# A change to a kernel

A Trainium2 kernel in raw Bass for eight cores. Each change is traced through the code before it is run; then its result is given, and at the end why.

## The inputs

From the reference program:

~~~python
D_MODEL = 1024
BATCH = 8
SEQ = 2048
DEPTH = 1
GRID_W = 64
CTX_LEN = 256
D_POOL = 1024
POOL_GROUPS = 4
POOL_WINDOWS = (2, 4, 8, 16)
POOL_GW = D_POOL // POOL_GROUPS
D_LRU = 1024
LRU_BLOCKS = 8
LRU_BW = D_LRU // LRU_BLOCKS
LRU_CONV_W = 4
LRU_C = 8.0
D_FF = 3 * D_MODEL
FFN_CONV_W = 3
N_MOD = 6
EPS = 1e-6
D_IN = D_POOL + 2 * D_LRU + 2 * D_MODEL
SPLITS = (D_POOL, D_POOL + D_LRU, D_POOL + 2 * D_LRU, D_POOL + 2 * D_LRU + D_MODEL)
def setup_inputs(seed: int = 0) -> dict:
    key = jax.random.key(seed)
    ks = jax.random.split(key, 32)
    f32 = jnp.float32
    def nrm(k, shape, scale):
        return jax.random.normal(k, shape, f32) * scale
    p_lam = jax.random.uniform(ks[19], (DEPTH, 2, D_LRU), f32, 0.9, 0.999)
    return {
        'x': nrm(ks[0], (BATCH, SEQ, D_MODEL), 1.0),
        'c': nrm(ks[1], (BATCH, D_MODEL), 1.0),
        'ctx': nrm(ks[2], (BATCH, CTX_LEN, D_MODEL), 1.0),
        'c_ctx': nrm(ks[3], (D_MODEL,), 1.0),
        'w_mod': nrm(ks[4], (DEPTH, D_MODEL, N_MOD * D_MODEL), D_MODEL ** -0.5),
        'b_mod': nrm(ks[5], (DEPTH, N_MOD * D_MODEL), 0.01),
        'g_pre_mix': 1.0 + nrm(ks[6], (DEPTH, D_MODEL), 0.05),
        'g_post_mix': 1.0 + nrm(ks[7], (DEPTH, D_MODEL), 0.05),
        'g_pre_ffn': 1.0 + nrm(ks[8], (DEPTH, D_MODEL), 0.05),
        'g_post_ffn': 1.0 + nrm(ks[9], (DEPTH, D_MODEL), 0.05),
        'w_in': nrm(ks[10], (DEPTH, D_MODEL, D_IN), D_MODEL ** -0.5),
        'pool_w': nrm(ks[11], (DEPTH, POOL_GROUPS, POOL_GW, POOL_GW), POOL_GW ** -0.5),
        'pool_scale': 1.0 + nrm(ks[12], (DEPTH, D_POOL), 0.1),
        'lru_conv_w': nrm(ks[13], (DEPTH, LRU_CONV_W, D_LRU), LRU_CONV_W ** -0.5),
        'lru_conv_b': nrm(ks[14], (DEPTH, D_LRU), 0.01),
        'lru_wa': nrm(ks[15], (DEPTH, 2, LRU_BLOCKS, LRU_BW, LRU_BW), LRU_BW ** -0.5),
        'lru_ba': nrm(ks[16], (DEPTH, 2, D_LRU), 0.01),
        'lru_wx': nrm(ks[17], (DEPTH, 2, LRU_BLOCKS, LRU_BW, LRU_BW), LRU_BW ** -0.5),
        'lru_bx': nrm(ks[18], (DEPTH, 2, D_LRU), 0.01),
        'lru_lambda': jnp.log(p_lam) - jnp.log1p(-p_lam),
        'w_proj_pool': nrm(ks[20], (DEPTH, D_POOL, D_MODEL), D_POOL ** -0.5),
        'w_proj_lru': nrm(ks[21], (DEPTH, D_LRU, D_MODEL), D_LRU ** -0.5),
        'w_out': nrm(ks[22], (DEPTH, D_MODEL, D_MODEL), D_MODEL ** -0.5),
        'w_up': nrm(ks[23], (DEPTH, D_MODEL, 2 * D_FF), D_MODEL ** -0.5),
        'ffn_conv_w': nrm(ks[24], (DEPTH, FFN_CONV_W, FFN_CONV_W, 1, D_FF), 1.0 / FFN_CONV_W),
        'ffn_conv_b': nrm(ks[25], (DEPTH, D_FF), 0.01),
        'w_down': nrm(ks[26], (DEPTH, D_FF, D_MODEL), D_FF ** -0.5),
    }
~~~

## The kernel

This version passes the check below. Parts that the changes do not touch are left out, as marked.

~~~python
import numpy as np
from contextlib import ExitStack
import concourse.bass as bass
import concourse.mybir as mybir
from concourse.bass_utils import run_bass_kernel_spmd
F32 = mybir.dt.float32
BF16 = mybir.dt.bfloat16
AF = mybir.ActivationFunctionType
ALU = mybir.AluOpType
NCORES = 8
D = 1024
T = 2048
CT = 256
TT = T + CT
EPS = 1e-6
KB = 1024
AW = 53200
POOL_WINDOWS = (2, 4, 8, 16)
SEGS = [(0, 256)] + [(256 + 512 * i, 512) for i in range(4)]
_VEC_SPEC = [("g_pre_mix", 8), ("g_post_mix", 8), ("g_pre_ffn", 8), ("g_post_ffn", 8), ("pool_scale", 8),
             ("lru_conv_w", 32), ("lru_conv_b", 8), ("lru_ba", 16), ("lru_bx", 16), ("lru_lambda", 16),
             ("ffn_conv_w", 216), ("ffn_conv_b", 24), ("b_mod", 48)]
VOFF = {}
# ... lines 24 to 27 left out
NV = _o
class Count:
    def __init__(self, sem, keys, step=1):
        self.sem, self.step, self.n = sem, step, 0
        self.at = {k: step * (i + 1) for i, k in enumerate(keys)}
        assert len(self.at) == len(keys)
    def __getitem__(self, key):
        return self.sem, self.at[key]
    def tick(self, key):
        self.n += self.step
        assert self.at[key] == self.n, (key, self.at[key], self.n)
        return self.sem, self.step
    @property
    def last(self):
        return self.sem, self.step * len(self.at)
class Carve:
    def __init__(self, arena, base, size):
        self.arena, self.end, self.cur = arena, base + size, base
    def _take(self, nbytes):
        off = self.cur
        self.cur = (off + nbytes + 63) // 64 * 64
        assert off % 4 == 0 and self.cur <= self.end, ("carve overflow", self.cur, self.end)
        return off
    def f(self, n):
        off = self._take(4 * n)
        return self.arena[:, off // 4: off // 4 + n]
    def b(self, n):
        off = self._take(2 * n)
        return self.arena[:, off // 4: off // 4 + n // 2].bitcast(BF16)
def build_program():
    nc = bass.Bass("TRN2", target_bir_lowering=False)
    def din(name, shape):
        return nc.dram_tensor(name, shape, F32, kind="ExternalInput").ap()
# ... lines 61 to 75 left out
    outT = nc.dram_tensor("outT", [D, T], F32, kind="ExternalOutput").ap()
    wupS = nc.dram_tensor("wupS", [24, 128, 2048], BF16, kind="Internal").ap()
    wdnS = nc.dram_tensor("wdnS", [8, 128, 3072], BF16, kind="Internal").ap()
    woutS = nc.dram_tensor("woutS", [8, 128, 1024], BF16, kind="Internal").ap()
    es = ExitStack()
    with es:
        arena = es.enter_context(nc.sbuf_tensor("arena", [128, AW], F32))
        ps = [es.enter_context(nc.psum_tensor("ps%d" % i, [128, 512], F32)) for i in range(8)]
        def count(name, keys, step=1):
            return Count(es.enter_context(nc.semaphore(name)), list(keys), step)
        def rows(ap, c):
            return ap.rearrange("p (r c) -> p r c", c=c)
        R_H = (0, 36 * KB)
        R_Y = (36 * KB, 64 * KB)
        R_S = (100 * KB, 84 * KB)
        R_W = (184 * KB, AW * 4 - 184 * KB)
# ... lines 92 to 102 left out
        W_DYN = (cw.cur, R_W[0] + R_W[1] - cw.cur)
        def V(name, i=0, n=1):
            o = VOFF[name] + i
            return vecs[:, o:o + n]
# ... lines 107 to 110 left out
        def MOD(which, c, r=0):
            return mod3[:, which * 8 + c, r:r + 1]
# ... lines 113 to 121 left out
        sdb = cy.f(512)
        xa3 = [rows(xa[si], SEGS[si][1]) for si in range(5)]
        xT3 = xT.rearrange("(c p) t -> p c t", p=128)
        cT3 = ctxT.rearrange("(c p) t -> p c t", p=128)
        oT3 = outT.rearrange("(c p) t -> p c t", p=128)
        h3 = rows(Carve(arena, *R_H).b(8 * TT), TT)
        cy = Carve(arena, *R_Y)
        ypool3 = rows(cy.b(8 * T), T)
        ylru3 = rows(cy.b(8 * T), T)
        cwd = Carve(arena, *W_DYN)
        lruw = cwd.b(4096)
        poolw = cwd.b(2048)
        winb = [cwd.b(1024) for _ in range(3)]
        cs = Carve(arena, *R_S)
        cnt3 = rows(cs.f(T), 64)
        PQ = [[cs.f(47 * 79), cs.f(47 * 79)] for _ in range(2)]
        dbf = [cs.b(T), cs.b(T)]
        cs = Carve(arena, *R_S)
        LOFF = 264
        upad = cs.b(2320)
        dgw = cs.b(32 * 128)
        m2b = cs.f(TT)
        xcb = m2b[:, 0:TT // 2].bitcast(BF16)
        xc = cs.f(TT)
        m2 = [cs.f(TT), m2b]
        ra = [cs.f(TT), cs.f(TT)]
        ib = [cs.f(TT), cs.f(TT)]
        gel = cs.f(T)
        cs = Carve(arena, *R_S)
        m3 = rows(cs.b(8 * T), T)
        S_C2 = cs.cur
        sgb = [[cs.f(512), cs.f(512)] for _ in range(2)]
        t12 = [[cs.f(512), cs.f(512)] for _ in range(2)]
        cwd = Carve(arena, *W_DYN)
        c1w = [[cwd.b(1024) for _ in range(4)] for _ in range(2)]
        cs = Carve(arena, S_C2, R_S[0] + R_S[1] - S_C2)
        sq2 = [cs.f(640), cs.f(640)]
        tm2 = [cs.f(640), cs.f(640)]
        sd2 = cs.f(640)
        rstd2 = cs.f(640)
        gpad = [cs.f(660) for _ in range(4)]
        mixB = cs.f(8 * 640)
        ssum2 = cs.f(640)
        prod = [cs.f(512)]
        cb = Carve(arena, 0, R_H[1] + R_Y[1])
        xt13 = rows(cb.f(8 * 640), 640)
        mixA = cb.f(8 * 640)
        hf3 = rows(cb.b(8 * 640), 640)
        a3 = rows(cb.b(24 * 512), 512)
        wupb = [cb.b(2048) for _ in range(3)]
        wdnb = [cb.b(3072) for _ in range(2)]
        prod.append(cb.f(512))
        mix3s = [rows(m, 640) for m in (mixA, mixB)]
        f3s = [rows(m[:, 0:8 * 512], 512) for m in (mixA, mixB)]
        gp3s = [rows(g, 66) for g in gpad]
        cwd = Carve(arena, *W_DYN)
        accb = [cwd.f(512) for _ in range(4)]
        acc3s = [rows(a, 64) for a in accb]
        wupb.append(cwd.b(2048))
        woutb = [cwd.b(1024) for _ in range(3)]
        XLOAD = {1: 0, 2: 1, 4: 2, 6: 3, 8: 4}
        XSTAT = {3: 0, 5: 1, 7: 2, 9: 3, 11: 4}
        G, N8, R4, R5, R2 = range(4), range(8), range(4), range(5), range(2)
        PASSES = [[1 << i for i in range(w.bit_length() - 1)] for w in POOL_WINDOWS]
        def by_pool(j):
            return j % 4 == 3
        def geom(tl):
            r0, r1 = max(8 * tl - 1, 0), min(8 * tl + 9, 32)
            ntok = (r1 - r0) * 64
            return r0, ntok, [(0, 512), (512, ntok - 512)]
        def pool_views(g, cl):
            w = POOL_WINDOWS[g]
            n = (32 + w - 1) * (64 + w - 1)
            return [rows(PQ[cl][i][:, 0:n], 64 + w - 1) for i in R2]
        def zero_borders(g, cl):
            w = POOL_WINDOWS[g]
            hw, Hp, Wp = w // 2, 32 + w - 1, 64 + w - 1
            Pv, Qv = pool_views(g, cl)
            out = [Pv[:, 0:hw, :], Pv[:, hw:hw + 32, 0:hw]]
            if hw > 1:
                out += [Pv[:, hw + 32:Hp, :], Pv[:, hw:hw + 32, hw + 64:Wp]]
            if w in (2, 8):
                out.append(Qv[:, 0:hw, 0:64])
                if hw > 1:
                    out.append(Qv[:, hw + 32:Hp, 0:64])
            return out
        win_order = [("u", 2 * g + cl) for g in G for cl in R2] + [("zu", 0)]
        for n in N8:
            win_order += [("zg", n)] + ([("zu", n + 1)] if n < 7 else [])
        win_at = {k: i for i, k in enumerate(win_order)}
        win_row = {k: (k[1] if k[0] == "u" else 8 + k[1] if k[0] == "zu" else 16 + k[1]) for k in win_order}
        d_vecs, d_ident, d_cc, d_cn1 = [count(n, [0], 16) for n in ("d_vecs", "d_ident", "d_cc", "d_cn1")]
        d_wmod = [count("d_wmod%d" % i, range(i, 12, 2), 16) for i in R2]
        d_x = [count("d_x%d" % i, [0], 16) for i in R5]
        d_lruw, d_poolw = count("d_lruw", R2, 16), count("d_poolw", [0], 16)
        d_win = [count("d_win%d" % i, win_order[i::3], 16) for i in range(3)]
        d_cast = count("d_cast", range(48), 16)
        d_c1w = [[count("d_c1w%d%d" % (s, i), range(s, 8, 2), 16) for i in R4] for s in R2]
        wo_keys = [(tl, oc) for tl in R4 for oc in N8]
        wup_keys = [(tl, j) for tl in R4 for j in range(24)]
        d_wo = [count("d_wo%d" % i, wo_keys[i::3], 16) for i in range(3)]
        d_wup = [count("d_wup%d" % i, wup_keys[i::4], 16) for i in range(4)]
        d_wdn = [count("d_wdn%d" % i, wo_keys[i::2], 16) for i in R2]
        d_xt = [count("d_xt%d" % c, R4, 16) for c in N8]
        d_out = count("d_out", R4, 16)
        pe_done = es.enter_context(nc.semaphore("pe_done"))
        s_ssil, s_modfm = count("s_ssil", [0]), count("s_modfm", [0])
        s_modrow = count("s_modrow", range(12))
# ... lines 230 to 235 left out
        s_upad = count("s_upad", [(n, si) for n in N8 for si in R5])
        s_xc = count("s_xc", [(n, si) for n in N8 for si in R5])
        gate_keys = [(n, d, k, si) for n in N8 for d in R2 for k in R2 for si in R5]
        s_gate = count("s_gate", gate_keys)
        s_decay = count("s_decay", [(n, d, i) for n in N8 for d in R2 for i in range(3)])
        s_gel = count("s_gel", [(n, t) for n in N8 for t in R4])
        s_sig = count("s_sig", [(oc, t, i) for oc in N8 for t in R4 for i in R2])
        s_mix = count("s_mix", [(tl, oc, s) for tl in R4 for oc in N8 for s in R2])
        s_sq = count("s_sq", [(tl, w, c) for tl in R4 for w in range(3) for c in N8])
        s_ln = count("s_ln", [(tl, w, s) for tl in R4 for w in range(3) for s in ((0, 1) if w < 2 else (0,))])
        s_rs = count("s_rs", [(tl, w) for tl in R4 for w in range(3)])
        s_hf = count("s_hf", [(tl, c) for tl in R4 for c in N8])
        s_gp = count("s_gp", [(tl, j, s) for tl in R4 for j in range(24) for s in R2])
        s_tap0 = count("s_tap0", wup_keys)
        s_gelu = count("s_gelu", wup_keys)
        s_f = count("s_f", wo_keys)
        s_addA = count("s_addA", [(si, c) for si in R5 for c in range(1, 8)])
        s_xn = count("s_xn", [(si, c) for si in R5 for c in N8])
        s_der = count("s_der", ["b0", "b1", "A1", "A1c", "GG1", "A2", "GG2", "hs1", "hb"])
        s_cn1, s_cnt = count("s_cn1", [0]), count("s_cnt", G)
        pass_keys = [(g, i, cl) for g in G for i in range(2 * len(PASSES[g])) for cl in R2]
        s_pass = count("s_pass", pass_keys)
        s_avg = count("s_avg", [(g, cl) for g in G for cl in R2])
        s_dev = count("s_dev", [(g, cl, t) for g in G for cl in R2 for t in R4])
        s_dgw = count("s_dgw", range(32))
        s_xcb = count("s_xcb", N8)
        s_b = count("s_b", [(n, d, i) for n in N8 for d in R2 for i in R2])
        s_scan = count("s_scan", [(n, d) for n in N8 for d in range(3)])
        s_ylru = count("s_ylru", [(n, i) for n in N8 for i in R2])
        s_m = count("s_m", [(oc, t, i) for oc in N8 for t in R4 for i in range(3)])
        s_add = count("s_add", [(tl, w, c) for tl in R4 for w in range(3) for c in range(1, 8)])
        s_x1 = count("s_x1", [(tl, c, i) for tl in R4 for c in N8 for i in R2])
        s_tn = count("s_tn", [(tl, c) for tl in R4 for c in N8])
        s_tap = count("s_tap", [(tl, p, tap, i) for tl in R4 for p in range(12) for tap in range(1, 9) for i in R2 if not by_pool(2 * p + i)])
        s_a = count("s_a", wup_keys)
        s_o = count("s_o", [(tl, oc, i) for tl in R4 for oc in N8 for i in R2])
        s_ones = count("s_ones", [0])
        s_zero = count("s_zero", [(g, cl, i) for g in G for cl in R2 for i in range(len(zero_borders(g, cl)))])
        s_upz = count("s_upz", [0])
        s_gpz = count("s_gpz", [(k, q) for k in R2 for q in R4])
        s_prod = count("s_prod", [(tl, j, tap) for tl in R4 for j in range(24) if by_pool(j) for tap in range(1, 9)])
        s_ptap = count("s_ptap", [(tl, j, tap) for tl in R4 for j in range(24) if by_pool(j) for tap in range(1, 9)])
        def conv_done(tl, j):
            return s_ptap[tl, j, 8] if by_pool(j) else s_tap[tl, j // 2, 8, j % 2]
        def gate_read(tl, j):
            return s_prod[tl, j, 8] if by_pool(j) else s_tap[tl, j // 2, 8, j % 2]
        def zero_last(g, cl):
            return s_zero[g, cl, len(zero_borders(g, cl)) - 1]
        full, bank = {}, {}
        freed = [None] * 8
        def take(key, by):
            full[key] = len(full) + 1
            bank[key] = b = (len(full) - 1) % 8
            before, freed[b] = freed[b], by
            return ps[b], before
        def pe(e):
            def proj(wt, si, b, n):
                o = SEGS[si][0]
                for k in N8:
                    i = e.matmul(b[:, 0:n], wt[:, k * 128:(k + 1) * 128], h3[:, k, o:o + n], start=k == 0, stop=k == 7)
                i.then_inc(pe_done, 1)
            def stat(key, by, src, n):
                b, before = take(key, by)
                e.wait_ge(*before)
                e.matmul(b[:, 0:n], ones, src, start=True, stop=True).then_inc(pe_done, 1)
            e.wait_ge(*s_ssil[0])
            e.wait_ge(*s_ones[0])
            for blk in range(12):
                b, before = take(("mod", blk), s_modrow[blk])
                e.wait_ge(*d_wmod[blk % 2][blk])
                if before:
                    e.wait_ge(*before)
                for k in N8:
                    i = e.matmul(b[0:2, :], s3[:, k, :], wmb[blk % 2][:, k * 512:(k + 1) * 512], start=k == 0, stop=k == 7)
                i.then_inc(pe_done, 1)
                if blk in XSTAT:
                    si = XSTAT[blk]
                    n = SEGS[si][1]
                    b, before = take(("statA", si), s_rsA[si, 0])
                    if before:
                        e.wait_ge(*before)
                    e.wait_ge(*s_addA[si, 7])
                    e.matmul(b[:, 0:n], ones, ssumA[:, 0:n], start=True, stop=True).then_inc(pe_done, 1)
            b, before = take(("modT", 0), s_modfm[0])
            e.wait_ge(*before)
            e.wait_ge(*d_ident[0])
            for oc in range(48):
                if oc % 4 == 0:
                    e.wait_ge(*s_modrow[oc // 4])
                i = e.matmul(b[:, 2 * oc:2 * oc + 2], modrow[0:2, oc * 128:(oc + 1) * 128], ident[0:2, 0:2], start=True, stop=True)
            i.then_inc(pe_done, 1)
            for g in G:
                for again in R2:
                    for cl in R2:
                        key = ("u", 2 * g + cl)
                        at = win_at[key]
                        e.wait_ge(*d_win[at % 3][key])
                        for t in R4:
                            by = s_dev[g, cl, t] if again else s_upool[g, cl, t]
                            b, before = take(("u", again, g, cl, t), by)
                            e.wait_ge(*before)
                            if g == 0:
                                e.wait_ge(*s_h[1 + t, 7])
# ... lines 339 to 352 left out
            for n in N8:
# ... lines 354 to 360 left out
                for si, (o, nn) in enumerate(SEGS):
                    base = o if si == 0 else LOFF - 2 + (o - 256)
                    b, before = take(("cv", n, si), s_xc[n, si])
                    e.wait_ge(*before)
# ... lines 365 to 384 left out
            for oc in N8:
                for t in R4:
                    c = slice(512 * t, 512 * t + 512)
                    for i, src in enumerate((ypool3, None, ylru3, None)):
                        by = s_sig[oc, t, i // 2] if i % 2 else s_m[oc, t, i // 2]
                        b, before = take(("c1", oc, t, i), by)
                        e.wait_ge(*before)
                        if t == 0:
                            e.wait_ge(*d_c1w[oc % 2][i][oc])
                        if src is None:
                            proj(c1w[oc % 2][i], 1 + t, b, 512)
                        else:
                            for k in N8:
                                j = e.matmul(b[:, :], c1w[oc % 2][i][:, k * 128:(k + 1) * 128], src[:, k, c], start=k == 0, stop=k == 7)
                            j.then_inc(pe_done, 1)
            def mixes(tl):
                r0, ntok, subs = geom(tl)
                for oc in N8:
                    wi = (8 * tl + oc) % 3
                    e.wait_ge(*d_wo[wi][tl, oc])
                    for s, (so, sn) in enumerate(subs):
                        b, before = take(("wo", tl, oc, s), s_mix[tl, oc, s])
                        e.wait_ge(*before)
                        for k in N8:
                            i = e.matmul(b[:, 0:sn], woutb[wi][:, k * 128:(k + 1) * 128],
                                         m3[:, k, r0 * 64 + so:r0 * 64 + so + sn], start=k == 0, stop=k == 7)
                        i.then_inc(pe_done, 1)
            def norm(tl, w, subs):
                e.wait_ge(*s_add[tl, w, 7])
                for s, (so, sn) in enumerate(subs):
                    stat(("st", tl, w, s), s_ln[tl, w, s], ssum2[:, so:so + sn], sn)
            e.wait_ge(*s_m.last)
            mixes(0)
            for tl in R4:
# ... lines 419 to 425 left out
                for p in range(12):
                    for j in (2 * p, 2 * p + 1):
                        wi = (24 * tl + j) % 4
                        e.wait_ge(*d_wup[wi][tl, j])
                        for s, (so, sn) in enumerate(subs):
                            b, before = take(("fg", tl, j, s), s_gp[tl, j, s])
                            e.wait_ge(*before)
                            for k in N8:
                                i = e.matmul(b[:, 0:sn], wupb[wi][:, k * 128:(k + 1) * 128], hf3[:, k, so:so + sn], start=k == 0, stop=k == 7)
                            i.then_inc(pe_done, 1)
                    for j in (2 * p, 2 * p + 1):
                        wi = (24 * tl + j) % 4
                        b, before = take(("fu", tl, j), s_a[tl, j])
                        e.wait_ge(*before)
                        for k in N8:
# ... lines 441 to 443 left out
                for oc in N8:
                    e.wait_ge(*d_wdn[oc % 2][tl, oc])
                    b, before = take(("dn", tl, oc), s_f[tl, oc])
                    e.wait_ge(*before)
                    for k in range(24):
# ... lines 449 to 451 left out
        def act(e):
            def filled(key):
                e.wait_ge(pe_done, full[key])
                return ps[bank[key]]
            e.wait_ge(*d_cc[0])
            e.activation(out=ssil, in_=ccs, func=AF.Silu).then_inc(*s_ssil.tick(0))
            for blk in range(12):
                b = filled(("mod", blk))
                e.activation(out=modrow[0:2, blk * 512:(blk + 1) * 512], in_=b[0:2, :], func=AF.Identity).then_inc(*s_modrow.tick(blk))
                if blk in XSTAT:
                    si = XSTAT[blk]
                    o, n = SEGS[si]
                    e.wait_ge(*d_x[si][0])
                    for c in N8:
                        if c == 0:
                            if si:
                                e.wait_ge(pe_done, full["statA", si - 1])
                            dst = ssumA
                        else:
                            if c > 2:
                                e.wait_ge(*s_addA[si, c - 2])
                            dst = sqb[c % 2]
                        e.activation(out=dst[:, 0:n], in_=xa3[si][:, c, :], func=AF.Square).then_inc(*s_sqA.tick((si, c)))
                    b = filled(("statA", si))
                    e.activation(out=sdb[:, 0:n], in_=b[:, 0:n], func=AF.Ln, scale=1.0 / D, bias=EPS).then_inc(*s_rsA.tick((si, 0)))
                    e.wait_ge(*s_rsA[si, 0])
                    e.activation(out=rstdA[:, o:o + n], in_=sdb[:, 0:n], func=AF.Exp, scale=-0.5).then_inc(*s_rsA.tick((si, 1)))
            b = filled(("modT", 0))
            e.activation(out=modfm, in_=b[:, 0:96], func=AF.Identity).then_inc(*s_modfm.tick(0))
            e.wait_ge(*d_vecs[0])
            e.activation(out=le, in_=V("lru_lambda", 0, 16), func=AF.Exp, scale=-1.0).then_inc(*s_lam.tick(0))
            e.wait_ge(*s_lam[0])
            e.activation(out=lsp, in_=le, func=AF.Ln, bias=1.0).then_inc(*s_lam.tick(1))
            e.wait_ge(*s_der["GG2"])
            for si, (o, n) in enumerate(SEGS):
                for c in N8:
                    sc, r = (A1c, 1) if si == 0 else (A1, 0)
                    e.wait_ge(*s_xn[si, c])
                    e.activation(out=h3[:, c, o:o + n], in_=xa3[si][:, c, :], func=AF.Identity, bias=MOD(0, c, r),
                                 scale=sc[:, c:c + 1]).then_inc(*s_h.tick((si, c)))
            for g, w in enumerate(POOL_WINDOWS):
                hw = w // 2
                for cl in R2:
                    e.wait_ge(*zero_last(g, cl))
                    for t in R4:
                        b = filled(("u", 0, g, cl, t))
                        e.activation(out=pool_views(g, cl)[0][:, hw + 8 * t:hw + 8 * t + 8, hw:hw + 64], in_=rows(b[:, :], 64),
                                     func=AF.Identity).then_inc(*s_upool.tick((g, cl, t)))
                for ol in R2:
                    for t in R4:
                        b = filled(("pw", g, ol, t))
                        if g + ol + t == 0:
                            e.wait_ge(*s_h.last)
                        e.activation(out=ypool3[:, 2 * g + ol, 512 * t:512 * t + 512], in_=b[:, :], func=AF.Identity,
                                     scale=V("pool_scale", 2 * g + ol)).then_inc(*s_ypool.tick((g, ol, t)))
            e.wait_ge(*s_upz[0])
            for n in N8:
                if n:
                    e.wait_ge(pe_done, full["cv", n - 1, 4])
                for si, (o, nn) in enumerate(SEGS):
                    po = 2 + o if si == 0 else LOFF + (o - 256)
                    b = filled(("zu", n, si))
                    e.activation(out=upad[:, po:po + nn], in_=b[:, 0:nn], func=AF.Identity).then_inc(*s_upad.tick((n, si)))
                if n:
                    e.wait_ge(*s_b[n - 1, 1, 1])
                for si, (o, nn) in enumerate(SEGS):
                    b = filled(("cv", n, si))
                    e.activation(out=xc[:, o:o + nn], in_=b[:, 0:nn], func=AF.Identity, bias=V("lru_conv_b", n)).then_inc(*s_xc.tick((n, si)))
                e.wait_ge(*s_der["hb"])
                for d in R2:
# ... lines 522 to 524 left out
                    for kind, dst in ((0, ra[d]), (1, ib[d])):
                        hb = hbias[:, kind * 16 + d * 8 + n:kind * 16 + d * 8 + n + 1]
                        for si, (o, nn) in enumerate(SEGS):
                            b = filled(("gate", n, d, kind, si))
                            e.activation(out=dst[:, o:o + nn], in_=b[:, 0:nn], func=AF.Tanh, bias=hb, scale=0.5).then_inc(*s_gate.tick((n, d, kind, si)))
                    hs = hs1[:, d * 8 + n:d * 8 + n + 1]
                    e.wait_ge(*s_gate[n, d, 0, 4])
                    e.activation(out=ra[d], in_=ra[d], func=AF.Exp, bias=hs, scale=hs).then_inc(*s_decay.tick((n, d, 0)))
                    e.wait_ge(*s_decay[n, d, 0])
                    e.activation(out=m2[d], in_=ra[d], func=AF.Square).then_inc(*s_decay.tick((n, d, 1)))
                    e.wait_ge(*s_decay[n, d, 1])
                    e.activation(out=m2[d], in_=m2[d], func=AF.Sqrt, scale=-0.25, bias=0.25).then_inc(*s_decay.tick((n, d, 2)))
                for t in R4:
                    b = filled(("zg", n, t))
                    e.activation(out=gel[:, 512 * t:512 * t + 512], in_=b[:, :], func=AF.Gelu_apprx_tanh).then_inc(*s_gel.tick((n, t)))
            e.wait_ge(*s_ylru.last)
            for oc in N8:
                for t in R4:
                    p = t % 2
                    for i in R2:
# ... lines 545 to 547 left out
                        elif oc:
                            e.wait_ge(*s_m[oc - 1, t + 2, i])
                        e.activation(out=sgb[p][i], in_=b[:, :], func=AF.Sigmoid).then_inc(*s_sig.tick((oc, t, i)))
            def mixes(tl):
                for oc in N8:
                    for s, (so, sn) in enumerate(geom(tl)[2]):
                        b = filled(("wo", tl, oc, s))
                        e.activation(out=mix3s[tl % 2][:, oc, so:so + sn], in_=b[:, 0:sn], func=AF.Identity).then_inc(*s_mix.tick((tl, oc, s)))
            def square(tl, w, c, src, ntok):
                if c == 0:
                    if (tl, w) != (0, 0):
                        key = ("st", tl, w - 1) if w else ("st", tl - 1, 2)
                        e.wait_ge(pe_done, full[key + ((1,) if w else (0,))])
                    dst = ssum2
                else:
                    if c > 2:
                        e.wait_ge(*s_add[tl, w, c - 2])
                    elif (tl, w) != (0, 0):
                        e.wait_ge(*s_add[(tl, w - 1, 5 + c) if w else (tl - 1, 2, 5 + c)])
                    dst = sq2[c % 2]
                e.activation(out=dst[:, 0:ntok], in_=src, func=AF.Square).then_inc(*s_sq.tick((tl, w, c)))
            def rstd(tl, w, subs):
                if (tl, w) != (0, 0):
                    e.wait_ge(*s_rs[(tl, w - 1) if w else (tl - 1, 2)])
                for s, (so, sn) in enumerate(subs):
                    b = filled(("st", tl, w, s))
                    e.activation(out=sd2[:, so:so + sn], in_=b[:, 0:sn], func=AF.Ln, scale=1.0 / D, bias=EPS).then_inc(*s_ln.tick((tl, w, s)))
                e.wait_ge(*s_ln[tl, w, len(subs) - 1])
                if w == 1:
                    e.wait_ge(*s_x1[tl, 7, 0])
                elif w == 2:
                    e.wait_ge(*s_tn[tl, 7])
                elif tl:
                    e.wait_ge(*s_o[tl - 1, 7, 0])
                ntok = subs[-1][0] + subs[-1][1]
                e.activation(out=rstd2[:, 0:ntok], in_=sd2[:, 0:ntok], func=AF.Exp, scale=-0.5).then_inc(*s_rs.tick((tl, w)))
            e.wait_ge(*s_m.last)
            mixes(0)
            for tl in R4:
                r0, ntok, subs = geom(tl)
                f3, mix3 = f3s[tl % 2], mix3s[tl % 2]
                for c in N8:
                    e.wait_ge(*s_mix[tl, c, 1])
                    square(tl, 0, c, mix3[:, c, 0:ntok], ntok)
                rstd(tl, 0, subs)
                if tl < 3:
                    if tl:
                        e.wait_ge(*d_out[tl - 1])
                    mixes(tl + 1)
                for c in N8:
                    e.wait_ge(*s_x1[tl, c, 1])
                    square(tl, 1, c, xt13[:, c, 0:ntok], ntok)
                rstd(tl, 1, subs)
                if tl:
                    e.wait_ge(pe_done, full["fu", tl - 1, 23])
                for c in N8:
                    e.wait_ge(*s_tn[tl, c])
                    e.activation(out=hf3[:, c, 0:ntok], in_=tm2[c % 2][:, 0:ntok], func=AF.Identity, bias=MOD(3, c),
                                 scale=A2[:, c:c + 1]).then_inc(*s_hf.tick((tl, c)))
                def gelus(p):
                    for i in R2:
                        j = 2 * p + i
                        e.wait_ge(*conv_done(tl, j))
                        e.activation(out=accb[j % 4], in_=accb[j % 4], func=AF.Gelu_apprx_tanh).then_inc(*s_gelu.tick((tl, j)))
                if tl in (0, 3):
                    e.wait_ge(*s_gpz[tl // 3, 3])
                for p in range(12):
                    for i in R2:
                        j = 2 * p + i
                        q = j % 4
                        row = r0 - (8 * tl - 1)
                        if p > 1:
                            e.wait_ge(*gate_read(tl, j - 4))
                        elif tl:
                            e.wait_ge(*gate_read(tl - 1, j + 20))
                        for s, (so, sn) in enumerate(subs):
                            b = filled(("fg", tl, j, s))
                            e.activation(out=gp3s[q][:, row:row + sn // 64, 1:65], in_=rows(b[:, 0:sn], 64), func=AF.Identity).then_inc(*s_gp.tick((tl, j, s)))
                            row += sn // 64
                        e.wait_ge(*s_gp[tl, j, 1])
                        if p > 1:
                            e.wait_ge(*s_a[tl, j - 4])
                        elif tl:
                            e.wait_ge(*s_a[tl - 1, j + 20])
                        e.activation(out=acc3s[q], in_=gp3s[q][:, 0:8, 0:64], func=AF.Identity, bias=V("ffn_conv_b", j),
                                     scale=V("ffn_conv_w", j)).then_inc(*s_tap0.tick((tl, j)))
                    if p:
                        gelus(p - 1)
                    if p % 2:
                        for tap in range(1, 9):
                            dy, dx = tap // 3, tap % 3
                            if tap > 2:
                                e.wait_ge(*s_ptap[tl, j, tap - 2])
                            elif j > 3:
                                e.wait_ge(*s_ptap[tl, j - 4, tap + 6])
                            elif tl:
                                e.wait_ge(*s_ptap[tl - 1, 23, tap + 6])
                            e.activation(out=rows(prod[tap % 2], 64), in_=gp3s[q][:, dy:dy + 8, dx:dx + 64], func=AF.Identity,
                                         scale=V("ffn_conv_w", tap * 24 + j)).then_inc(*s_prod.tick((tl, j, tap)))
                gelus(11)
                for oc in N8:
                    b = filled(("dn", tl, oc))
                    e.activation(out=f3[:, oc, :], in_=b[:, :], func=AF.Identity).then_inc(*s_f.tick((tl, oc)))
                    e.wait_ge(*s_f[tl, oc])
                    square(tl, 2, oc, f3[:, oc, :], 512)
                rstd(tl, 2, [(0, 512)])
        def dve(e):
            for blk in range(12):
                if blk in XSTAT:
                    si = XSTAT[blk]
                    o, n = SEGS[si]
                    for c in range(1, 8):
                        e.wait_ge(*s_sqA[si, c])
                        if c > 1:
# ... lines 662 to 682 left out
            e.wait_ge(*s_h.last)
            e.wait_ge(pe_done, full["modT", 0])
            for g, w in enumerate(POOL_WINDOWS):
                hw = w // 2
# ... lines 687 to 691 left out
                views = [pool_views(g, cl) for cl in R2]
                np_ = len(PASSES[g])
                for i in range(2 * np_):
                    k = PASSES[g][i % np_]
                    for cl in R2:
                        src, dst = views[cl][i % 2], views[cl][1 - i % 2]
                        if i == 0:
                            e.wait_ge(*s_upool[g, cl, 3])
                        else:
                            e.wait_ge(*s_pass[g, i - 1, cl])
                        if i < np_:
                            nl = 64 + w - 1 - (2 * k - 1)
                            o, a, b = (dst[:, hw:hw + 32, 0:nl], src[:, hw:hw + 32, 0:nl], src[:, hw:hw + 32, k:k + nl])
                        else:
                            nr = 32 + w - 1 - (2 * k - 1)
                            o, a, b = dst[:, 0:nr, 0:64], src[:, 0:nr, 0:64], src[:, k:k + nr, 0:64]
                        e.tensor_tensor(out=o, in0=a, in1=b, op=ALU.add).then_inc(*s_pass.tick((g, i, cl)))
                e.wait_ge(*s_cnt[g])
                for cl in R2:
# ... lines 711 to 713 left out
                    if g:
                        e.wait_ge(pe_done, full["pw", g - 1, 1, 3])
                    for t in R4:
                        e.wait_ge(pe_done, full["u", 1, g, cl, t])
                        e.tensor_tensor(out=rows(dbf[cl][:, 512 * t:512 * t + 512], 64), in0=views[cl][1][:, 8 * t:8 * t + 8, 0:64],
                                        in1=rows(ps[bank["u", 1, g, cl, t]][:, :], 64), op=ALU.subtract).then_inc(*s_dev.tick((g, cl, t)))
            e.wait_ge(*s_dev.last)
            e.wait_ge(*d_ident[0])
            for i in range(32):
                e.tensor_scalar(out=dgw[:, i * 128:(i + 1) * 128], in0=ident, scalar1=V("lru_conv_w", i), scalar2=None, op0=ALU.mult).then_inc(*s_dgw.tick(i))
            e.wait_ge(pe_done, full["pw", 3, 1, 3])
            for n in N8:
                if n:
# ... lines 727 to 729 left out
                for d in R2:
# ... lines 731 to 736 left out
                    if d == 0:
                        e.tensor_tensor_scan(out=ib[0], data0=ra[0], data1=ib[0], initial=0.0, op0=ALU.mult, op1=ALU.add).then_inc(*s_scan.tick((n, 0)))
                    else:
                        e.tensor_tensor_scan(out=ib[1][:, 0:256][:, ::-1], data0=ra[1][:, 0:256][:, ::-1], data1=ib[1][:, 0:256][:, ::-1],
                                             initial=0.0, op0=ALU.mult, op1=ALU.add).then_inc(*s_scan.tick((n, 1)))
# ... lines 742 to 750 left out
            for oc in N8:
                for t in R4:
# ... lines 753 to 757 left out
                    for i in R2:
                        e.wait_ge(pe_done, full["c1", oc, t, 2 * i])
                        e.wait_ge(*s_sig[oc, t, i])
                        e.tensor_tensor(out=t12[p][i], in0=ps[bank["c1", oc, t, 2 * i]][:, :], in1=sgb[p][i], op=ALU.mult).then_inc(*s_m.tick((oc, t, i)))
                    e.wait_ge(*s_m[oc, t, 1])
                    e.tensor_tensor(out=m3[:, oc, 512 * t:512 * t + 512], in0=t12[p][0], in1=t12[p][1], op=ALU.add).then_inc(*s_m.tick((oc, t, 2)))
            def adds(tl, w, ntok):
                for c in range(1, 8):
                    e.wait_ge(*s_sq[tl, w, c])
                    if c > 1:
                        e.wait_ge(*s_add[tl, w, c - 1])
                    e.tensor_tensor(out=ssum2[:, 0:ntok], in0=ssum2[:, 0:ntok], in1=sq2[c % 2][:, 0:ntok], op=ALU.add).then_inc(*s_add.tick((tl, w, c)))
            for tl in R4:
# ... lines 771 to 788 left out
                for c in N8:
                    if c > 1:
                        e.wait_ge(*s_hf[tl, c - 2])
                    else:
                        e.wait_ge(*s_x1[tl, 6 + c, 1])
                    e.tensor_tensor(out=tm2[c % 2][:, 0:ntok], in0=xt13[:, c, 0:ntok], in1=rstd2[:, 0:ntok], op=ALU.mult).then_inc(*s_tn.tick((tl, c)))
                def mults(p):
                    for j in (2 * p, 2 * p + 1):
                        e.wait_ge(pe_done, full["fu", tl, j])
                        e.wait_ge(*s_gelu[tl, j])
                        e.tensor_tensor(out=a3[:, j, :], in0=accb[j % 4], in1=ps[bank["fu", tl, j]][:, :], op=ALU.mult).then_inc(*s_a.tick((tl, j)))
                if tl:
                    e.wait_ge(pe_done, full["dn", tl - 1, 7])
                for p in range(12):
                    for tap in range(1, 9):
                        dy, dx = tap // 3, tap % 3
                        for i in R2:
# ... lines 806 to 809 left out
                            if tap == 1:
                                e.wait_ge(*s_tap0[tl, j])
                            else:
                                e.wait_ge(*s_tap[tl, p, tap - 1, i])
                            e.scalar_tensor_tensor(out=acc3s[q], in0=gp3s[q][:, dy:dy + 8, dx:dx + 64], scalar=V("ffn_conv_w", tap * 24 + j), in1=acc3s[q],
                                                   op0=ALU.mult, op1=ALU.add).then_inc(*s_tap.tick((tl, p, tap, i)))
                        if tap == 1 and p:
# ... lines 817 to 820 left out
                for oc in N8:
                    tm = tm2[oc % 2]
                    if oc > 1:
                        e.wait_ge(*s_o[tl, oc - 2, 1])
                    else:
                        e.wait_ge(*s_hf[tl, 6 + oc])
                    e.tensor_tensor(out=tm[:, 0:512], in0=f3[:, oc, :], in1=rstd2[:, 0:512], op=ALU.mult).then_inc(*s_o.tick((tl, oc, 0)))
# ... lines 828 to 830 left out
        def pool(e):
            e.memset(ones, 1.0).then_inc(*s_ones.tick(0))
            e.wait_ge(pe_done, full["modT", 0])
            e.wait_ge(*s_h.last)
            for i in R2:
                e.dma_start(out=lruw[:, 2048 * i:2048 * i + 2048], in_=lruw_d[:, 2048 * i:2048 * i + 2048]).then_inc(*d_lruw.tick(i))
            e.dma_start(out=poolw, in_=poolw_d[:, :]).then_inc(*d_poolw.tick(0))
            def load_win(key, before):
                i = win_at[key]
                if before:
                    e.wait_ge(pe_done, full[before])
                e.dma_start(out=winb[i % 3], in_=win[win_row[key]]).then_inc(*d_win[i % 3].tick(key))
            cast = [0]
            def casts():
                for _ in range(5):
                    i = cast[0]
                    if i < 48:
                        if i < 8:
                            o, s = woutS[i], wout[i]
                        elif i < 32:
                            o, s = wupS[i - 8], wup[i - 8]
                        else:
                            c = slice(0, 2048) if i % 2 == 0 else slice(2048, 3072)
                            o, s = wdnS[(i - 32) // 2][:, c], wdown[(i - 32) // 2][:, c]
                        e.dma_start(out=o, in_=s).then_inc(*d_cast.tick(i))
                        cast[0] += 1
            last_use = []
            for g in G:
# ... lines 859 to 863 left out
                for cl in R2:
                    i = 2 * g + cl
                    load_win(("u", i), last_use[i - 3] if i > 2 else None)
                    last_use.append(("u", 1, g, cl, 3))
                casts()
            e.wait_ge(*s_dev.last)
            e.wait_ge(pe_done, full["pw", 3, 1, 3])
            e.memset(upad, 0.0).then_inc(*s_upz.tick(0))
            load_win(("zu", 0), last_use[5])
            last_use.append(("zu", 0, 4))
            for n in N8:
# ... lines 875 to 879 left out
                casts()
            e.wait_ge(pe_done, full["zg", 7, 3])
            for oc in N8:
                for i, s in enumerate((wpp[oc], win[24 + oc], wpl[oc], win[32 + oc])):
                    if oc > 1:
                        e.wait_ge(pe_done, full["c1", oc - 2, 3, i])
                    e.dma_start(out=c1w[oc % 2][i], in_=s).then_inc(*d_c1w[oc % 2][i].tick(oc))
            e.wait_ge(*s_m.last)
            for q in R4:
                e.memset(gpad[q], 0.0).then_inc(*s_gpz.tick((0, q)))
            for tl in R4:
# ... lines 891 to 894 left out
                for j in range(24):
                    if by_pool(j):
                        e.wait_ge(*s_tap0[tl, j])
                        for tap in range(1, 9):
                            e.wait_ge(*s_prod[tl, j, tap])
                            if tap > 1:
                                e.wait_ge(*s_ptap[tl, j, tap - 1])
                            e.tensor_tensor(out=accb[j % 4], in0=accb[j % 4], in1=prod[tap % 2], op=ALU.add).then_inc(*s_ptap.tick((tl, j, tap)))
        def sp(e):
            e.dma_start(out=vecs, in_=vecs_d[:, :]).then_inc(*d_vecs.tick(0))
            e.dma_start(out=ident, in_=ident_d[:, :]).then_inc(*d_ident.tick(0))
            e.dma_start(out=ccs, in_=cc[:, :]).then_inc(*d_cc.tick(0))
            for blk in range(12):
                if blk > 1:
                    e.wait_ge(pe_done, full["mod", blk - 2])
                e.dma_start(out=wmb[blk % 2], in_=wmod[blk]).then_inc(*d_wmod[blk % 2].tick(blk))
                if blk in XLOAD:
                    si = XLOAD[blk]
                    o, n = SEGS[si]
                    e.dma_start(out=xa3[si], in_=cT3[:, :, :] if si == 0 else xT3[:, :, o - 256:o - 256 + n]).then_inc(*d_x[si].tick(0))
            e.dma_start(out=cn1, in_=cnt_d[0:1, :].partition_broadcast(128)).then_inc(*d_cn1.tick(0))
            def load_wo(tl):
                for oc in N8:
                    u = 8 * tl + oc
                    if u > 2:
                        v = u - 3
                        e.wait_ge(pe_done, full["wo", v // 8, v % 8, 1])
                    e.dma_start(out=woutb[u % 3], in_=woutS[oc]).then_inc(*d_wo[u % 3].tick((tl, oc)))
            e.wait_ge(*d_cast.last)
            e.wait_ge(pe_done, full["c1", 7, 3, 3])
            load_wo(0)
            for tl in R4:
# ... lines 927 to 933 left out
                for j in range(24):
                    u = 24 * tl + j
                    if u > 3:
                        v = u - 4
                        e.wait_ge(pe_done, full["fu", v // 24, v % 24])
                    e.dma_start(out=wupb[u % 4], in_=wupS[j]).then_inc(*d_wup[u % 4].tick((tl, j)))
                for oc in N8:
                    u = 8 * tl + oc
                    if u > 1:
                        v = u - 2
                        e.wait_ge(pe_done, full["dn", v // 8, v % 8])
                    e.dma_start(out=wdnb[u % 2], in_=wdnS[oc]).then_inc(*d_wdn[u % 2].tick((tl, oc)))
                e.wait_ge(*s_o[tl, 7, 1])
# ... lines 947 to 955 left out
def _fm(v, nch):
    v = np.asarray(v, np.float32)
    lead = v.shape[:-1]
    r = v.reshape(lead + (nch, 128))
    r = np.moveaxis(r, -1, 0)
    return np.ascontiguousarray(r.reshape(128, -1))
def _wtile(w, kch, och):
    w = np.asarray(w, np.float32)
    r = w.reshape(kch, 128, och, 128).transpose(2, 1, 0, 3)
    return np.ascontiguousarray(r.reshape(och, 128, kch * 128))
def _window_counts():
    out = np.zeros((4, 96), np.float32)
    for gi, w in enumerate(POOL_WINDOWS):
        def cnt1(n):
            pos = np.arange(n)
            lo = np.clip(pos - w // 2, 0, n)
            hi = np.clip(pos + w - w // 2, 0, n)
            return (hi - lo).astype(np.float32)
        out[gi, 0:32] = cnt1(32)
        out[gi, 32:96] = cnt1(64)
    return out.reshape(1, 384)
# ... lines 977 to 1015 left out
_CACHE = {}
def kernel(**inputs):
    in_maps = prep_inputs(**inputs)
    if "nc" not in _CACHE:
        _CACHE["nc"] = build_program()[0]
    nc = _CACHE["nc"]
    res = run_bass_kernel_spmd(nc, in_maps, core_ids=list(range(NCORES)))
    out = np.stack([np.asarray(r["outT"], np.float32).T for r in res.results], axis=0)
    return np.ascontiguousarray(out.astype(np.float32))
~~~

## The check

Each version is built for the chip and then run in the instruction-level simulator with its race detector on. The run must end, and the outputs must be finite and agree with the reference within bounds. A version can fail by a data race, a semaphore race, a deadlock, NaN or inf, wrong values, a read of memory that it has not written, or a refusal by the build. The simulator fills memory that was never written with NaN and refuses most reads of bytes that still belong to an earlier tile.

## Change 1, to the kernel above

~~~diff
--- before.py
+++ after.py
@@ -176,7 +176,8 @@
         gp3s = [rows(g, 66) for g in gpad]
         cwd = Carve(arena, *W_DYN)
         accb = [cwd.f(512) for _ in range(4)]
-        acc3s = [rows(a, 64) for a in accb]
+        accs = [ps[5][:, :], ps[6][:, :], ps[7][:, :], accb[3]]
+        acc3s = [rows(a, 64) for a in accs]
         wupb.append(cwd.b(2048))
         woutb = [cwd.b(1024) for _ in range(3)]
         XLOAD = {1: 0, 2: 1, 4: 2, 6: 3, 8: 4}
@@ -283,9 +284,11 @@
             return s_zero[g, cl, len(zero_borders(g, cl)) - 1]
         full, bank = {}, {}
         freed = [None] * 8
+        turn = [0]
         def take(key, by):
             full[key] = len(full) + 1
-            bank[key] = b = (len(full) - 1) % 8
+            bank[key] = b = turn[0] % (5 if key[0] in ("wo", "st", "fg", "fu", "dn") else 8)
+            turn[0] = b + 1
             before, freed[b] = freed[b], by
             return ps[b], before
         def pe(e):
@@ -608,7 +611,7 @@
                     for i in R2:
                         j = 2 * p + i
                         e.wait_ge(*conv_done(tl, j))
-                        e.activation(out=accb[j % 4], in_=accb[j % 4], func=AF.Gelu_apprx_tanh).then_inc(*s_gelu.tick((tl, j)))
+                        e.activation(out=accb[j % 4], in_=accs[j % 4], func=AF.Gelu_apprx_tanh).then_inc(*s_gelu.tick((tl, j)))
                 if tl in (0, 3):
                     e.wait_ge(*s_gpz[tl // 3, 3])
                 for p in range(12):
~~~

### Trace

1. Hunks in order.
 - Views: `accs` puts accumulators for j%4 = 0, 1, 2 in PSUM banks 5, 6, 7 and keeps slot 3 in SBUF `accb[3]`; `acc3s` now views these.
 - `take`: the bank comes from `turn[0]`, modulo 5 for "wo", "st", "fg", "fu", "dn", else modulo 8; `turn[0]` becomes b + 1.
 - `gelus`: reads `accs[j % 4]`, writes `accb[j % 4]`.

2. Operands. A bank holds 512 fp32, and `rows(a, 64)` gives 8 x 64, the shape tap 0 writes. The taps' `scalar_tensor_tensor` reads `gp3s[q]` from SBUF and `acc3s[q]` from PSUM: one PSUM tensor input, which the Trainium skill's PSUM page permits. `mults` reads `accb[j % 4]` (SBUF) and the "fu" bank: again one. GpSimd adds only where `by_pool(j)`, j%4 = 3, into SBUF `accb[3]`. All legal, with 4-byte writes.

3. Do banks 5 to 7 still hold "c1" data when tap 0 first writes them? ScalarE passes `e.wait_ge(*s_m.last)` before the tile loop, and every `s_m` product follows its matmul and sigmoid. Closed. Later matmuls in this phase land in banks 0 to 4 only.

4. Reuse of an accumulator: tap 0 of j waits `s_a[tl, j - 4]`, which follows `s_gelu[tl, j - 4]`, the last read of `accs[q]`, and the last read of `accb[q]`. Tap 0 to taps is `s_tap0`, taps to gelu is `conv_done`. The banks change hands by semaphore, so no collision arises here.

5. Before this phase the modulus is 8 and b runs as the old `(len(full) - 1) % 8` did. At the change `turn[0]` is at most 8, so b lies in 0..4, and `freed[b]` still names that bank's last holder. "wo" and "st" banks are released by ScalarE (`s_mix`, `s_ln`) as it evacuates them. The lines of the PE tile prologue (419 to 425) are left out; the next step does not depend on where the rotation starts.

6. Does five-bank rotation still let the FFN loop advance? Each PE trip p takes, in order: fg(j0,0), fg(j0,1), fg(j1,0), fg(j1,1), fu(j0), fu(j1), six takes. Number them 0 to 5 for p = 0 and 6 to 11 for p = 1. Take n now gets the bank of take n - 5 and waits its release:
 - take 5, fu(1): waits take 0, `s_gp[0,0,0]`;
 - take 6, fg(2,0): waits take 1, `s_gp[0,0,1]`;
 - take 7, fg(2,1): waits take 2, `s_gp[0,1,0]`;
 - take 8, fg(3,0): waits take 3, `s_gp[0,1,1]`;
 - take 9, fg(3,1): waits take 4, fu(0), whose `by` is `s_a[0,0]`.

7. Who raises `s_a[0,0]`? `mults(0)` on VectorE, after `e.wait_ge(*s_gelu[tl, j])` with j = 0. Who raises `s_gelu[0,0]`? ScalarE in `gelus(0)`, called at p = 1 by `if p: gelus(p - 1)`, after the whole `for i in R2` loop of p = 1. In that loop, i = 1 is j = 3, and for s = 1 it runs `b = filled(("fg", tl, j, s))`, a wait on `pe_done` for fg(0,3,1).

8. Could that wait be met otherwise? `pe_done` counts one per take in PE program order, and the threshold `full[key]` is take 9's own number; only take 9's matmuls reach it. PE is stopped at `e.wait_ge(*before)` ahead of them. ScalarE's queue is in order, so `gelus(0)` cannot move ahead of its stalled wait. The circle is PE fg(0,3,1) -> `s_a[0,0]` -> `s_gelu[0,0]` -> ScalarE at fg(0,3,1) -> PE.

9. Is the same circle in the eight-bank version? There take 9 waited take 1 (`s_gp`), and fu(0), take 4, was next wanted by take 12, fg(4,0) at p = 2, when ScalarE had already issued `gelus(0)`. So the older rotation had slack that five banks lack. The left-out VectorE lines 806 to 809 and 817 to 820 cannot break the circle, since `mults` carries its own `s_gelu` wait.

10. Does anything fail sooner? Mixes, statistics and the first FFN trip only use releases made by ScalarE's preceding evacuations, and p = 0 needs only `s_gp`. Steps 2 to 4 leave no race or illegal operand beforehand. The stop is expected on every schedule in the first tile, at p = 1, with PE, ScalarE, VectorE and then the loaders waiting for ever. Forecast: a deadlock.

Verdict before the run: it deadlocks (chance of passing: 3 in 100).

### Result

The version deadlocked.

~~~text
DeadlockException: Deadlock detected!
simulate(): machine quiescent with 5 timeline(s) still parked — deadlock:
  Core 0: PE waits for DVE, DVE waits for ACT, ACT waits for PE.
  Core 0: PE is stuck at I-3763 (EventSemaphore, just before kernel.py:437): s_a (Sem186) is 0 and must be >= 1. DVE I-11741 (TensorTensor, kernel.py:802) would add 1, but comes 1 instruction after I-11740, where DVE is stuck; 95 more instructions would add to it.
  Core 0: DVE is stuck at I-11740 (EventSemaphore, just before kernel.py:802): s_gelu (Sem166) is 0 and must be >= 1. ACT I-8943 (Activation, kernel.py:614) would add 1, but comes 5 instructions after I-8938, where ACT is stuck; 95 more instructions would add to it.
  Core 0: ACT is stuck at I-8938 (EventSemaphore, just before kernel.py:628): pe_done (Sem143) is 559 and must be >= 560. PE I-3771 (Matmult, kernel.py:437) would add 1, but comes 8 instructions after I-3763, where PE is stuck; 358 more instructions would add to it.
  Core 0: SP is stuck at I-14524 (EventSemaphore, just before kernel.py:942): pe_done (Sem143) is 559 and must be >= 561. PE I-3771 (Matmult, kernel.py:437) would add 1, but comes 8 instructions after I-3763, where PE is stuck; 358 more instructions would add to it.
  Core 0: PL is stuck at I-13860 (EventSemaphore, just before kernel.py:905): s_tap0 (Sem165) is 3 and must be >= 4. ACT I-8941 (Activation, kernel.py:635) would add 1, but comes 3 instructions after I-8938, where ACT is stuck; 92 more instructions would add to it.
~~~

## Trying a fix

Steps 6 to 8 found it: PE's `s_a` >= 1 is `s_a[0, 0]`, DVE's `s_gelu` >= 1 is `s_gelu[0, 0]`, and ACT's `pe_done` >= 560 is take 9, fg(0,3,1). The modulus 5 is at fault; "fu" must hold banks the next trip's "fg" never needs.

~~~diff
--- before.py
+++ after.py
@@ -288,6 +288,10 @@
         def take(key, by):
             full[key] = len(full) + 1
-            bank[key] = b = turn[0] % (5 if key[0] in ("wo", "st", "fg", "fu", "dn") else 8)
-            turn[0] = b + 1
+            if key[0] == "fu":
+                b = 3 + key[2] % 2
+            else:
+                b = turn[0] % (3 if key[0] in ("wo", "st", "fg", "dn") else 8)
+                turn[0] = b + 1
+            bank[key] = b
             before, freed[b] = freed[b], by
             return ps[b], before
~~~

Banks 0 to 2 are now released only by ScalarE evacuations in take order, so every "fg" of trip p + 1 fills while banks 3 and 4 hold fu(2p) and fu(2p+1). fu(2p+2) then waits `s_a` of 2p, reachable once trip p + 1 has its taps 0. `freed` still follows each bank. The remaining risk is a race on the PSUM accumulators or an order in left-out lines that the deadlock hid; both look small. Chance of passing: 88 in 100.

The patched version passed the check.

The run bears the cause out: the check passes with accumulators 0 to 2 still in PSUM. It was not run on a chip. The patch cures the fault. It gives up look-ahead: fu(j) waits `s_a` of j - 2, and the other takes share three banks. "released only by ScalarE evacuations" is false at first use: three neighbouring "c1" holders include at least one that VectorE's `s_m` releases, already met through `s_m.last`.

## Why change 1 failed

The rule comes from the code: a bank's next take must not need a release that ScalarE enables only after reading that take. Eight banks protected the same lines, since fu(0)'s bank was next wanted by take 12, fg(4,0), at p = 2.

A chip would hang too (not run): the Trainium skill's page on debugging hangs lists unsatisfiable semaphore waits as a cause.

The trace in hindsight. The forecast was right, by the real cause. Steps 6 to 8 decided it.

Two clauses of step 10 are false. The first: "`p = 0` needs only `s_gp`". Only take 5 waits `s_gp[0,0,0]`; takes 0 to 4 wait holders from before the loop, likely released by `s_ln` or `s_mix` (the lines that order them, 419 to 425, are left out), as that sentence's first half implies. The second: mixes do not "only use releases made by ScalarE's preceding evacuations". The first "wo" takes wait "c1" holders, and a holder with `i` = 0 or 2 is released by VectorE's `s_m`; PE has already passed `e.wait_ge(*s_m.last)`, so nothing stalls there. The verdict is untouched.

Step 9 sets aside the left-out VectorE lines; the message confirms that VectorE sits at the `s_gelu` wait. Steps 2 to 4, on PSUM accumulators, are borne out in the simulator by the patched version, which keeps them.

To carry over. When a change gives a rotating set of PSUM banks fewer members, recount which earlier take each new take must wait for, and check that this release does not depend on an engine that is itself waiting, earlier in its own queue, for the new take.
